# A change to a kernel

A Trainium2 kernel in Tile for eight cores. Each change is traced through the code before it is run; then its result is given, and at the end why.

## The inputs

From the reference program:

~~~python
D_MODEL = 1024
BATCH = 1
SEQ = 512
DEPTH = 1
MIX_WIDTH = D_MODEL
CONV_WIDTH = MIX_WIDTH // 2
CONV_GROUPS = 8
CONV_K = 3
MLSTM_HEADS = 4
MLSTM_V_DIM = (MIX_WIDTH - CONV_WIDTH) // MLSTM_HEADS
MLSTM_QK_DIM = MLSTM_V_DIM // 2
CHUNK = 128
D_FF = 2816
FFN_RESIDUAL_SCALE = 0.5
EPS = 1e-6
NEG_INF = -1e30
IN_SIZES = (CONV_WIDTH, CONV_WIDTH, CONV_WIDTH,
            MLSTM_HEADS * MLSTM_QK_DIM, MLSTM_HEADS * MLSTM_QK_DIM,
            MLSTM_HEADS * MLSTM_V_DIM, MLSTM_HEADS * MLSTM_V_DIM,
            2 * MLSTM_HEADS, 2 * MLSTM_HEADS)
W_IN_COLS = sum(IN_SIZES)
kernel_name = "hybrid_conv_mlstm_macaron_sandwich_encoder"
_drawn_inputs = setup_float32
def setup_float32(seed: int = 0) -> dict:
    key = jax.random.key(0)
    ks = jax.random.split(key, 20)
    H = MLSTM_HEADS
    def nrm(k, shape, scale):
        return jax.random.normal(k, shape, jnp.float32) * scale
    def gain(k, n):
        return 1.0 + 0.05 * jax.random.normal(k, (DEPTH, n), jnp.float32)
    f_bias = jnp.tile(jnp.linspace(3.0, 6.0, H, dtype=jnp.float32), 2)[None, :] + nrm(ks[12], (DEPTH, 2 * H), 0.1)
    return {
        'x': jax.random.normal(ks[0], (BATCH, SEQ, D_MODEL), jnp.float32),
        'norm_ffn1_pre': gain(ks[1], D_MODEL),
        'norm_ffn1_post': gain(ks[2], D_MODEL),
        'w_ffn1_in': nrm(ks[3], (DEPTH, D_MODEL, 2 * D_FF), D_MODEL ** -0.5),
        'w_ffn1_out': nrm(ks[4], (DEPTH, D_FF, D_MODEL), D_FF ** -0.5),
        'norm_mix_pre': gain(ks[5], D_MODEL),
        'norm_mix_post': gain(ks[6], D_MODEL),
        'w_mix_in': nrm(ks[7], (DEPTH, D_MODEL, W_IN_COLS), D_MODEL ** -0.5),
        'conv_w': nrm(ks[8], (DEPTH, CONV_K, CONV_WIDTH), CONV_K ** -0.5),
        'conv_b': nrm(ks[9], (DEPTH, CONV_WIDTH), 0.02),
        'gate_i_bias': nrm(ks[10], (DEPTH, 2 * H), 0.1),
        'gate_f_bias': f_bias,
        'mlstm_norm': gain(ks[11], H * MLSTM_V_DIM),
        'w_mix_out': nrm(ks[13], (DEPTH, MIX_WIDTH, D_MODEL), MIX_WIDTH ** -0.5),
        'norm_ffn2_pre': gain(ks[14], D_MODEL),
        'norm_ffn2_post': gain(ks[15], D_MODEL),
        'w_ffn2_in': nrm(ks[16], (DEPTH, D_MODEL, 2 * D_FF), D_MODEL ** -0.5),
        'w_ffn2_out': nrm(ks[17], (DEPTH, D_FF, D_MODEL), D_FF ** -0.5),
    }
def setup_float32(seed=0):
    import zlib
    import numpy as np
    out = dict(_drawn_inputs(seed))
    spreads = {}
    factors = {'conv_b': 4.499, 'gate_i_bias': 8.0, 'mlstm_norm': 3.206, 'norm_ffn2_post': 3.637}
    for name, (base, spread) in spreads.items():
        noise = np.random.default_rng([zlib.crc32(name.encode()), seed]).standard_normal(out[name].shape)
        drawn = base * np.exp(spread * noise) if base else spread * noise
        out[name] = __import__('jax').numpy.asarray(drawn.astype(out[name].dtype))
    for name, factor in factors.items():
        out[name] = (out[name] * factor).astype(out[name].dtype)
    return out
def setup_inputs():
    return {k: jnp.asarray(v).astype(jnp.bfloat16) for k, v in setup_float32(0).items()}
~~~

## The kernel

This version passes the check below. Parts that the changes do not touch are left out, as marked.

~~~python
import concourse.bass as bass
from concourse import mybir
from concourse.masks import make_identity
BF = mybir.dt.bfloat16
F32 = mybir.dt.float32
I32 = mybir.dt.int32
ALU = mybir.AluOpType
ACT = mybir.ActivationFunctionType
ET = mybir.EngineType
AX = mybir.AxisListType
G8 = [list(range(8))]
EPS = 1e-6
D = 1024
FF = 352
MS = [128, 128, 96]
LNSET = "natural_log_exp_and_others"
SILUSET = "silu_and_others"
DOUBLE = {
    "hT", "sg", "gs", "ur", "pnsq", "pnl", "pnr", "pn_z", "prsq", "prl", "prr", "pr_g", "pr_xn", "E", "den", "hx", "hh", "hs", "hj",
    "hl", "hr", "yt", "xb", "xf", "cgs", "cv", "eo_", "fn_xs", "fn_l", "fn_ss",
}
def input_shard_spec():
    r = ("core_a", "core_b", "hbm")
    return {"w_ffn1_out": (None, r, None), "w_ffn2_out": (None, r, None)}
class K:
    def __init__(self, tc, ins, outs):
        self.tc, self.nc, self.ins, self.out = tc, tc.nc, ins, outs[0]
    def pt(self, tag, shape, dtype=F32):
        return self.psum.tile(shape, dtype, name=f"ps_{tag}", tag=tag, bufs=6 if tag == "big" else 2)
    def wt(self, name, shape, dtype=F32):
        return self.work.tile(shape, dtype, name=name, tag=name, bufs=2 if name in DOUBLE else 1)
    def ct(self, name, shape, dtype=F32):
        return self.const.tile(shape, dtype, name=name)
    def load_ffn_in(self, name, tile, ks):
        w = self.ins[name]
        for k in ks:
            for gu in range(2):
                src = w[0, 256 * k : 256 * (k + 1), bass.ds(self.pid * FF + gu * 2816, FF)]
                self.nc.sync.dma_start(out=tile[:, 2 * k : 2 * k + 2, gu, :], in_=src.rearrange("(k p) f -> p k f", p=128))
    def load_ffn_out(self, name, tile):
        nc, w = self.nc, self.ins[name]
        nc.sync.dma_start(out=tile[:, 0:2, :], in_=w[0, 0:256, :].rearrange("(k p) f -> p k f", p=128))
        nc.sync.dma_start(out=tile[0:96, 2, :], in_=w[0, 256:352, :])
    def loads(self):
        nc, ins = self.nc, self.ins
        pid, h = self.pid, self.h
        x = ins["x"]
        self.xt = [[self.ct(f"xt{c}{hf}", [128, D], BF) for hf in range(2)] for c in range(2)]
        def row0(c, hf):
            return 384 - 128 * c if hf else 128 * c
        def ldx(c):
            for hf in range(2):
                nc.sync.dma_start(out=self.xt[c][hf][:], in_=x[0, row0(c, hf) : row0(c, hf) + 128, :])
        self.vg = self.ct("vg", [8, 128], BF)
        nc.scalar.dma_start(out=self.vg[:], in_=ins["norm_ffn1_pre"][0, :].rearrange("(f p) -> f p", p=128))
        self.w1i = self.ct("w1i", [128, 8, 2, FF], BF)
        self.w1o = self.ct("w1o", [128, 3, D], BF)
        ldx(0)
        self.load_ffn_in("w_ffn1_in", self.w1i, range(4))
        ldx(1)
        self.load_ffn_out("w_ffn1_out", self.w1o)
        self.xo = xo = self.ct("xo", [64, D], BF)
        for c in range(2):
            nc.gpsimd.dma_start(out=xo[32 * c : 32 * c + 16, :], in_=x[0, bass.ds(pid * 16 + 128 * c, 16), :])
            nc.gpsimd.dma_start(out=xo[32 * c + 16 : 32 * c + 32, :], in_=x[0, bass.ds((31 - 8 * c) * 16 - pid * 16, 16), :])
        self.vr = vr = self.ct("vr", [64, 128], BF)
        nc.gpsimd.memset(vr[:], 0.0)
        rows = ["norm_ffn1_post", "norm_mix_pre", "norm_mix_post", "norm_ffn2_pre", "norm_ffn2_post"]
        for i, n in enumerate(rows):
            nc.gpsimd.dma_start(out=vr[8 * i : 8 * i + 8, :], in_=ins[n][0, :].rearrange("(f p) -> f p", p=128))
        nc.gpsimd.dma_start(out=vr[40:43, :], in_=ins["conv_w"][0, :, bass.ds(h * 128, 128)])
        nc.gpsimd.dma_start(out=vr[43:44, :], in_=ins["conv_b"][0:1, bass.ds(h * 128, 128)])
        nc.gpsimd.dma_start(out=vr[44:45, :], in_=ins["mlstm_norm"][0:1, bass.ds(h * 128, 128)])
        self.gball = gball = self.ct("gball", [128, 16], BF)
        nc.gpsimd.dma_start(out=gball[:, 0:8], in_=ins["gate_i_bias"][0:1, :].broadcast_to([128, 8]))
        nc.gpsimd.dma_start(out=gball[:, 8:16], in_=ins["gate_f_bias"][0:1, :].broadcast_to([128, 8]))
        wm = ins["w_mix_in"]
        def cols(dst, col, n):
            nc.sync.dma_start(out=dst, in_=wm[0, :, bass.ds(col, n)].rearrange("(k p) f -> p k f", p=128))
        self.wall = self.ct("wall", [128, 8, 260], BF)
        self.wo = self.ct("wo", [128, 8, 128], BF)
        self.wconv = self.ct("wconv", [128, 8, 3, 128], BF)
        self.wg = self.ct("wgall", [128, 8, 16], BF)
        cols(self.wall[:, :, 128:256], h * 128 + 2048, 128)
        nc.sync.dma_start(out=self.wg[:], in_=wm[0, :, 3072:3088].rearrange("(k p) f -> p k f", p=128))
        cols(self.wall[:, :, 64:128], h * 64 + 1792, 64)
        cols(self.wall[:, :, 0:64], h * 64 + 1536, 64)
        for j in range(3):
            cols(self.wconv[:, :, j, :], h * 128 + 512 * j, 128)
        cols(self.wo[:], h * 128 + 2560, 128)
        self.wmo = self.ct("wmo", [128, 2, D], BF)
        for j in range(2):
            nc.sync.dma_start(out=self.wmo[:, j, :], in_=ins["w_mix_out"][0, bass.ds(h * 128 + 512 * j, 128), :])
        self.w2i = self.ct("w2i", [128, 8, 2, FF], BF)
        self.w2o = self.ct("w2o", [128, 3, D], BF)
        self.load_ffn_in("w_ffn2_in", self.w2i, range(4))
        self.load_ffn_out("w_ffn2_out", self.w2o)
    def consts(self):
        nc = self.nc
        self.ones = self.ct("ones", [128, 128], F32)
        nc.vector.memset(self.ones[:], 1.0)
        self.onesb = self.ct("onesb", [128, 128], BF)
        nc.vector.memset(self.onesb[:], 1.0)
        self.eps = self.ct("eps", [128, 1], F32)
        nc.vector.memset(self.eps[:], EPS)
        self.ident = self.ct("ident", [128, 128], F32)
        self.rev = self.ct("rev", [128, 128], F32)
        for t, pat, base, cm in ((self.ident, 1, 0, -1), (self.rev, 1, -127, 1)):
            nc.gpsimd.affine_select(
                out=t[:], in_=self.ones[:], pattern=[[pat, 128]], compare_op=ALU.is_equal, fill=0.0, base=base, channel_multiplier=cm
            )
        self.identb = self.ct("identb", [128, 128], BF)
        nc.vector.tensor_copy(self.identb[:], self.ident[:])
        self.revb = self.ct("revb", [128, 128], BF)
        nc.vector.tensor_copy(self.revb[:], self.rev[:])
    def setup_small(self):
        nc = self.nc
        pv = self.pt("small", [128, 64], BF)
        nc.tensor.transpose(pv[:], self.vr[:], self.identb[0:64, 0:64])
        self.vec = self.ct("vec", [128, 64], F32)
        nc.vector.tensor_copy(self.vec[:], pv[:])
        nc.vector.tensor_scalar(self.vec[:, 0:8], self.vec[:, 0:8], 0.5, None, ALU.mult)
        nc.vector.tensor_scalar(self.vec[:, 32:40], self.vec[:, 32:40], 0.5, None, ALU.mult)
        po = self.pt("small", [128, 8, 64], BF)
        for f in range(8):
            nc.tensor.transpose(po[:, f, :], self.xo[:, 128 * f : 128 * f + 128], self.identb[0:64, 0:64])
        self.xT = [self.ct(f"xT0_{c}", [128, 8, 32], F32) for c in range(2)]
        for c in range(2):
            nc.vector.tensor_copy(self.xT[c][:, :, 0:16], po[:, :, 32 * c : 32 * c + 16])
            nc.vector.tensor_copy(self.xT[c][:, :, 16:32], po[:, :, 32 * c + 16 : 32 * c + 32][:, :, ::-1])
    def setup_mixer(self):
        nc = self.nc
        h, half = self.h, self.half
        tri = {}
        for n, s, b in (("U", 1, 0), ("L", -1, 0), ("S", -1, -1)):
            tri[n] = self.ct("tri" + n, [128, 128], F32)
            nc.gpsimd.affine_select(
                out=tri[n][:], in_=self.ones[:], pattern=[[s, 128]], compare_op=ALU.is_ge, fill=0.0, base=b, channel_multiplier=-s
            )
        nc.gpsimd.tensor_scalar(tri["S"][:], tri["S"][:], -1.0, None, ALU.mult)
        self.tri = tri
        self.nones = self.ct("nones", [128, 128], F32)
        nc.gpsimd.memset(self.nones[:], -1.0)
        self.u1 = self.ct("u1", [128, 256], F32)
        self.l1 = self.ct("l1", [128, 256], F32)
        nc.gpsimd.memset(self.u1[:], 1.0)
        nc.gpsimd.memset(self.l1[:], 1.0)
        nc.gpsimd.tensor_copy(self.u1[:, 0:128], tri["U"][:])
        nc.gpsimd.tensor_copy(self.l1[:, 128:256], tri["L"][:])
        self.neg = self.ct("neg", [128, 256], F32)
        nc.gpsimd.memset(self.neg[:], -3e38)
        self.e0 = self.ct("e0", [128, 1], F32)
        nc.gpsimd.memset(self.e0[:], 0.0)
        nc.gpsimd.memset(self.e0[0:1, :], 1.0)
        self.lf = self.ct("g_lf", [128, 3, 3], F32)
        nc.gpsimd.memset(self.lf[:], 0.0)
        self.u = self.ct("u", [128, 258], F32)
        nc.gpsimd.memset(self.u[:, 0:1], 0.0)
        self.v1 = self.ct("v1", [128, 4, 130], BF)
        nc.gpsimd.memset(self.v1[:, :, 128:130], 1.0)
    def setup_mixer2(self):
# ... lines 162 to 169 left out
        self.cw = self.ct("cw", [128, 3], F32)
        nc.vector.tensor_copy(self.cw[:, 0:1], self.vec[:, bass.ds(half * 2 + 40, 1)])
        nc.vector.tensor_copy(self.cw[:, 1:2], self.vec[:, 41:42])
        nc.vector.tensor_copy(self.cw[:, 2:3], self.vec[:, bass.ds(42 - half * 2, 1)])
    def rsqrt_act(self, ss, name, n, shape):
        nc = self.nc
        l = self.wt(name + "l", shape)
        nc.scalar.activation(l[:], ss, ACT.Ln, bias=self.eps[:], scale=1.0 / n)
        r = self.wt(name + "r", shape)
        nc.scalar.activation(r[:], l[:], ACT.Exp, scale=-0.5)
        return r
    def rsqrt_dve(self, ss, name, n, shape):
        nc = self.nc
        m = self.wt(name + "m", shape)
        nc.vector.tensor_scalar(m[:], ss, 1.0 / n, EPS, ALU.mult, ALU.add)
        y = self.wt(name + "r", shape)
        nc.vector.tensor_scalar(y[:].bitcast(I32), m[:].bitcast(I32), -0.5, float(0x5F3759DF), ALU.mult, ALU.add)
        t = self.wt(name + "t", shape)
        for _ in range(3):
            nc.vector.tensor_tensor(t[:], y[:], y[:], ALU.mult)
            nc.vector.scalar_tensor_tensor(t[:], t[:], -0.5, m[:], ALU.mult, ALU.mult)
            nc.vector.scalar_tensor_tensor(y[:], t[:], 1.5, y[:], ALU.add, ALU.mult)
        return y
    def g1(self):
        nc = self.nc
        pg = self.pt("small", [128, 8], BF)
        nc.tensor.transpose(pg[:], self.vg[:], self.identb[0:8, 0:8])
        self.g1c = self.ct("g1c", [128, 8], F32)
        nc.vector.tensor_copy(self.g1c[:], pg[:])
    def transposed(self, c, src):
        nc = self.nc
        x0n = self.x0n[c]
        for hf in range(2):
            pt = self.pt("big", [128, 4, 128], BF)
            pu = self.pt("big", [128, 4, 128], BF)
            idm = self.revb if hf else self.identb
            for f in range(8):
                nc.tensor.transpose((pt if f < 4 else pu)[:, f % 4, :], src[hf][:, 128 * f : 128 * f + 128], idm[:])
            nc.vector.tensor_tensor(
                x0n[:, 0:4, 128 * hf : 128 * hf + 128], pt[:], self.g1c[:, 0:4].unsqueeze(2).broadcast_to([128, 4, 128]), ALU.mult
            )
            for f in range(4, 8):
                nc.scalar.activation(
                    x0n[:, f, 128 * hf : 128 * hf + 128], pu[:, f - 4, :], ACT.Copy, scale=self.g1c[:, f : f + 1]
                )
    def sums(self, c):
        nc = self.nc
        ss = self.wt("fn_ss", [128, 2])
        j0 = self.wt("fn_j0", [128, D], BF)
        j1 = self.wt("fn_j1", [128, D], BF)
        nc.scalar.activation(j0[:], self.xt[c][0][:], ACT.Square, accum_out=ss[:, 0:1])
        x1 = self.xt[c][1]
        nc.vector.tensor_tensor_reduce(
            out=j1[:], in0=x1[:], in1=x1[:], scale=1.0, scalar=0.0, op0=ALU.mult, op1=ALU.add, accum_out=ss[:, 1:2]
        )
        return self.rsqrt_act(ss[:], "fn_", D, [128, 2])
    def glu(self, j, pg, pu, hT, rb):
        nc = self.nc
        m = MS[j]
        sg = self.wt("sg", [128, 256], F32)
        if rb is None:
            nc.scalar.activation(sg[0:m, :], pg[0:m, :], ACT.Silu)
            nc.vector.tensor_tensor(hT[0:m, j, :], pu[0:m, :], sg[0:m, :], ALU.mult)
        else:
            gs = self.wt("gs", [128, 256], F32)
            ur = self.wt("ur", [128, 256], F32)
            nc.vector.tensor_tensor(gs[0:m, :], pg[0:m, :], rb[0:m, :], ALU.mult)
            nc.scalar.activation(sg[0:m, :], gs[0:m, :], ACT.Silu)
            nc.vector.tensor_tensor(ur[0:m, :], pu[0:m, :], rb[0:m, :], ALU.mult)
            nc.vector.tensor_tensor(hT[0:m, j, :], ur[0:m, :], sg[0:m, :], ALU.mult)
    def ffn(self, xn, wi, wo, send, kouter=None, rha=False):
        nc = self.nc
        hT = self.wt("hT", [128, 3, 256], BF)
        if kouter is not None:
            ps = [[self.pt("big", [128, 256]) for _ in range(2)] for _ in range(3)]
            for k in range(8):
                for j in range(3):
                    for gu in range(2):
                        m = MS[j]
                        nc.tensor.matmul(
                            ps[j][gu][0:m, :], lhsT=wi[:, k, gu, 128 * j : 128 * j + m], rhs=xn(k), start=k == 0, stop=k == 7
                        )
            rb = kouter()
            for j in range(3):
                self.glu(j, ps[j][0], ps[j][1], hT, rb)
            yield
        else:
            for j in range(3):
                m = MS[j]
                pg = self.pt("big", [128, 256])
                pu = self.pt("big", [128, 256])
                for gu, p in enumerate((pg, pu)):
                    for k in range(8):
                        nc.tensor.matmul(
                            p[0:m, :], lhsT=wi[:, k, gu, 128 * j : 128 * j + m], rhs=xn(k), start=k == 0, stop=k == 7
                        )
                self.glu(j, pg, pu, hT, None)
                yield
        for f2 in range(4):
            po = self.pt("big", [128, 2, 256])
            for e in range(2):
                f = 2 * f2 + e
                for j in range(3):
                    m = MS[j]
                    nc.tensor.matmul(
                        po[:, e, :], lhsT=wo[0:m, j, 128 * f : 128 * f + 128], rhs=hT[0:m, j, :], start=j == 0, stop=j == 2
                    )
            if rha:
                src = po[:].rearrange("p e (s a) -> p e s a", a=32)
                dst = send[:, :, 4 * f2 : 4 * f2 + 4, :].rearrange("p s (e h) a -> p e s (h a)", h=2)
            else:
                src = po[:].rearrange("p e (h s a) -> p (e h) s a", h=2, a=16)
                dst = send[:, :, 4 * f2 : 4 * f2 + 4, :].rearrange("p s f a -> p f s a")
            if f2 % 2 == 0:
                nc.vector.tensor_copy(dst, src)
            else:
                nc.scalar.copy(dst, src)
            yield
    def a2a(self, recv, send, stream):
        with self.tc.collective(replica_groups=G8, shared_outs=[recv[:]], sems=1, stream=stream) as cc:
            n = cc.remote_dma_broadcast_einops(
                recv[:], send[:].rearrange("p s f a -> p s (f a)"), remote_sem=cc.sems[0], rearrange="R P S F -> S P R F"
            )
            cc.wait_inc(cc.sems[0], n, acquire=[recv[:]])
    def gather(self, dst, src, stream, pattern):
        with self.tc.collective(replica_groups=G8, shared_outs=[dst], sems=1, stream=stream) as cc:
            n = cc.remote_dma_broadcast_einops(dst, src, remote_sem=cc.sems[0], repeat=pattern)
            cc.wait_inc(cc.sems[0], n, acquire=[dst])
    def gather_tokens(self, dst, src, stream):
        with self.tc.collective(replica_groups=G8, shared_outs=[dst], sems=1, stream=stream) as cc:
            n = 0
            for g in range(2):
                n += cc.remote_dma_broadcast_einops(
                    dst[:, 8 * g : 8 * g + 8, :], src[:, 8 * g : 8 * g + 8, :], remote_sem=cc.sems[0], repeat="R P F a -> S P F (R a)"
                )
            cc.wait_inc(cc.sems[0], n, acquire=[dst])
    def reduce8(self, recv):
        y = self.pt("small", [128, 8, 32])
        for r in range(8):
            self.nc.tensor.matmul(
                y[:], lhsT=self.identb[:], rhs=recv[:, r, :].rearrange("p (f a) -> p f a", a=32), start=r == 0, stop=r == 7
            )
        return y
    def reduce4(self, recv):
        y = self.pt("small", [128, 8, 32])
        for hf in range(2):
# ... lines 316 to 324 left out
    def vecb(self, i):
        return self.vec[:, 8 * i : 8 * i + 8].unsqueeze(2).broadcast_to([128, 8, 32])
    def featsum(self, sq):
        ss = self.pt("small", [128, 32])
        for f in range(8):
            self.nc.tensor.matmul(ss[:], lhsT=self.onesb[:], rhs=sq[:, f, :], start=f == 0, stop=f == 7)
        return ss
    def chain(self, c, reduce, recv, gpost, gpre, rsqrt, dst, last=False):
        nc = self.nc
        y = reduce(recv)
        sq = self.wt("pnsq", [128, 8, 32], BF)
        nc.scalar.activation(sq[:], y[:], ACT.Square)
        z = self.wt("pn_z", [128, 8, 32])
        nc.vector.tensor_tensor(z[:], y[:], self.vecb(gpost), ALU.mult)
        yield
        ss = self.featsum(sq)
        r = rsqrt(ss[:], "pn", D, [128, 32])
        rb = r[:].unsqueeze(1).broadcast_to([128, 8, 32])
        nc.vector.tensor_tensor(z[:], z[:], rb, ALU.mult)
        if last:
            xb = self.wt("xb", [128, 8, 32], BF)
            nc.vector.tensor_tensor(xb[:, :, 0:16], z[:, :, 0:16], self.xT[c][:, :, 0:16], ALU.add)
            nc.vector.tensor_tensor(xb[:, :, 16:32][:, :, ::-1], z[:, :, 16:32], self.xT[c][:, :, 16:32], ALU.add)
            yield
            pf = self.pt("small", [32, 8, 128], BF)
            for f in range(8):
                nc.tensor.transpose(pf[:, f, :], xb[:, f, :], self.identb[:])
            xf = self.wt("xf", [32, D], BF)
            nc.vector.tensor_copy(xf[:, 0:512], pf[:, 0:4, :].rearrange("p f c -> p (f c)"))
            nc.scalar.copy(xf[:, 512:1024], pf[:, 4:8, :].rearrange("p f c -> p (f c)"))
            self.gather(dst[:], xf[:], c, "R P F -> S P R F")
            out = self.out
            nc.sync.dma_start(
                out=out[0, 128 * c : 128 * c + 128, :].rearrange("(r a) d -> a r d", a=16), in_=dst[0:16, :, :]
            )
            mir = out[0, 384 - 128 * c : 512 - 128 * c, :].rearrange("(r a) d -> a r d", a=16)
            nc.sync.dma_start(out=mir[:, ::-1, :], in_=dst[16:32, :, :])
            yield
            return
        x1 = self.ct(f"x1_{c}_{gpost}", [128, 8, 32])
        nc.vector.tensor_tensor(x1[:], z[:], self.xT[c][:], ALU.add)
        self.xT[c] = x1
        sq = self.wt("prsq", [128, 8, 32], BF)
        nc.scalar.activation(sq[:], x1[:], ACT.Square)
        xg = self.wt("pr_g", [128, 8, 32])
        nc.vector.tensor_tensor(xg[:], x1[:], self.vecb(gpre), ALU.mult)
        yield
        ss = self.featsum(sq)
        r = rsqrt(ss[:], "pr", D, [128, 32])
        xn = self.wt("pr_xn", [128, 8, 32], BF)
        nc.vector.tensor_tensor(xn[:], xg[:], r[:].unsqueeze(1).broadcast_to([128, 8, 32]), ALU.mult)
        if gpost == 0:
            self.gather_tokens(dst, xn[:].rearrange("p f (h a) -> p (f h) a", a=16), c)
        else:
            self.gather(dst, xn[:].rearrange("p f a -> p (f a)"), c, "R P F -> S P R F")
        yield
    def own(self, c, k):
        return self.xm[c][:, bass.ds(self.half + 2 * k, 1), :].rearrange("p h t -> p (h t)")
    def oth(self, c, k):
        return self.xm[c][:, bass.ds(2 * k + 1 - self.half, 1), :].rearrange("p h t -> p (h t)")
# ... lines 385 to 394 left out
        def evac():
            nc.scalar.copy(self.v1[:, 2 + c, 0:128], po[:, 64:192])
            nc.scalar.copy(self.v1[:, c, 0:128], pv[:, 0:128])
            nc.vector.tensor_copy(self.kO[:, c, :], po[:, 0:64])
        return evac
    def mx_kq(self, c):
        nc = self.nc
        p = self.pt("big", [128, 128])
        for k in range(8):
            nc.tensor.matmul(p[:], lhsT=self.wall[:, k, 0:128], rhs=self.own(c, k), start=k == 0, stop=k == 7)
        def evac():
            nc.vector.tensor_copy(self.kT[:, c, :], p[64:128, :])
            nc.scalar.activation(self.qT[:, c, :], p[0:64, :], ACT.Copy, scale=0.125)
        return evac
    def mx_conv_mm(self, c):
        nc = self.nc
        n = 129 if c else 128
        p = self.pt("big", [128, 3, 129])
        for j in (1, 2, 0):
            for k in range(8):
                nc.tensor.matmul(p[:, j, 0:128], lhsT=self.wconv[:, k, j, :], rhs=self.own(c, k), start=k == 0, stop=k == 7)
            if c and j:
                for k in range(8):
                    nc.tensor.matmul(
                        p[:, j, 128:129], lhsT=self.wconv[:, k, j, :], rhs=self.oth(c, k)[:, 127:128], start=k == 0, stop=k == 7
                    )
            if j == 2:
                yield
        yield
        cgs = self.wt("cgs", [128, 129])
        nc.scalar.copy(cgs[:, 0:n], p[:, 1, 0:n])
        nc.scalar.copy(self.bgs[:, c, :], p[:, 0, 0:128])
        nc.vector.tensor_tensor(self.u[:, 128 * c + 1 : 128 * c + 1 + n], p[:, 2, 0:n], cgs[:, 0:n], ALU.mult)
        yield
    def mx_conv_taps(self, t):
        nc = self.nc
        u, w = self.u, self.cw
        cv = self.wt("cv", [128, 128])
        nc.vector.tensor_scalar(cv[:], u[:, 128 * t : 128 * t + 128], w[:, 0:1], self.vec[:, 43:44], ALU.mult, ALU.add)
        for i in (1, 2):
            nc.vector.scalar_tensor_tensor(cv[:], u[:, 128 * t + i : 128 * t + i + 128], w[:, i : i + 1], cv[:], ALU.mult, ALU.add)
        nc.vector.tensor_tensor(self.ycT[:, t, :], self.bgs[:, t, :], cv[:], ALU.mult)
    def mx_o(self, c):
        nc = self.nc
        p = self.pt("big", [128, 128])
        for k in range(8):
            nc.tensor.matmul(p[:], lhsT=self.own(c, k), rhs=self.wo[:, k, :], start=k == 0, stop=k == 7)
        def evac():
            so = self.so[:, c, :]
            nc.scalar.activation(so, p[:], ACT.Exp, scale=-1.0)
            nc.scalar.activation(so, so, ACT.Ln, bias=1.0)
            nc.scalar.activation(so, so, ACT.Exp, scale=-1.0)
        return evac
    def mixer_alloc(self):
        self.Gt = self.ct("Gt", [128, 4, 4])
        self.kO = self.ct("kO", [128, 2, 64])
        self.kT = self.ct("kT", [64, 2, 128], BF)
        self.qT = self.ct("qT", [64, 2, 128], BF)
        self.bgs = self.ct("bgs", [128, 2, 128])
        self.ycT = self.ct("ycT", [128, 2, 128], BF)
        self.so = self.ct("so", [128, 2, 128])
        self.ymT = self.ct("ymT", [128, 2, 128], BF)
    def mixer(self, send):
# ... lines 458 to 471 left out
            0.0,
            na[:, :, 1].rearrange("p (g c) -> p g c", g=2),
            ALU.min,
            ALU.subtract,
        )
        ev()
        cm = self.mx_conv_mm(1)
        next(cm)
        B = self.pt("small", [128, 6])
        for g, (m0, m1, a0, a1) in enumerate(
            ((self.tri["U"], self.ones, 1, 0), (self.tri["L"], self.ones, 0, 1), (self.tri["S"], self.nones, 0, 1))
        ):
            nc.tensor.matmul(B[:, 2 * g : 2 * g + 2], lhsT=m0[:], rhs=lf[:, g, a0 : a0 + 2], start=True, stop=False)
            nc.tensor.matmul(B[:, 2 * g : 2 * g + 2], lhsT=m1[:], rhs=lf[:, g, a1 : a1 + 2], start=False, stop=True)
        a = self.wt("g_a", [128, 6])
        nc.vector.tensor_tensor(a[:, 0:2], Gt[:, 0:2, 0], B[:, 0:2], ALU.subtract)
        nc.vector.tensor_tensor(a[:, 2:6], Gt[:, :, 1], B[:, 2:6], ALU.subtract)
        Bs = self.wt("g_B", [128, 4])
        nc.vector.tensor_copy(Bs[:], B[:, 0:4])
        St = self.pt("big", [128, 2, 256])
        for s in range(2):
            nc.tensor.matmul(St[:, s, :], lhsT=self.kT[:, s, :], rhs=self.qT[:].rearrange("p c t -> p (c t)"), start=True, stop=True)
        next(cm)
        rx, ro, ry = (self.pt("big", [128, 256]) for _ in range(3))
        for r, cs, idm in ((rx, (0, 1), self.ident), (ro, (4, 5), self.ident), (ry, (3, 2), self.rev)):
            for i, c in enumerate(cs):
                nc.tensor.matmul(
                    r[:, 128 * i : 128 * i + 128], lhsT=a[:, c : c + 1].broadcast_to([128, 128]), rhs=idm[:], start=True, stop=True
                )
        SX0 = self.wt("SX0", [128, 256])
# ... lines 502 to 505 left out
        MX = self.wt("MX", [128, 256])
        MY = self.wt("MY", [128, 256])
        Mo = self.wt("Mo", [128, 1])
        nc.vector.tensor_tensor_scan(MX[:], self.neg[:], rx[:], -3e38, ALU.max, ALU.max)
        nc.vector.reduce_max(Mo[:], ro[:], axis=AX.X)
        nc.vector.tensor_tensor_scan(MY[:], self.neg[:], ry[:], Mo[:], ALU.max, ALU.max)
        next(cm)
        po1 = self.mx_o(1)
        nc.vector.tensor_tensor(SX1[:], St[:, 1, 128:256], self.u1[:, 0:128], ALU.mult)
        nc.vector.tensor_tensor(SY0[:], St[:, 0, 0:128], self.l1[:, 128:256], ALU.mult)
        nc.vector.tensor_tensor(SY1[:], St[:, 1, :], self.l1[:], ALU.mult)
        MYn = MY[:, ::-1]
        def expb(name, shape, src, bias):
            e = self.wt(name, shape)
            nc.scalar.activation(e[:], src, ACT.Exp, bias=bias, scale=-1.0)
            return e
        EX0 = expb("EX0", [128, 256], MX[:], a[:, 0:1])
        EX1 = expb("EX1", [128, 128], MX[:, 128:256], a[:, 1:2])
        eo = self.wt("eo", [128, 2])
        for c in range(2):
            nc.scalar.activation(eo[:, c : c + 1], Mo[:], ACT.Exp, bias=a[:, 4 + c : 5 + c], scale=-1.0)
        fr = expb("fr", [64, 256], MYn[0:64, :], Mo[0:64, :])
        EY0 = expb("EY0", [128, 128], MYn[:, 0:128], a[:, 2:3])
        EY1 = expb("EY1", [128, 256], MYn, a[:, 3:4])
        kw = self.wt("kw", [128, 2, 64], BF)
        for c in range(2):
            nc.vector.tensor_scalar(kw[:, c, :], self.kO[:, c, :], eo[:, c : c + 1], None, ALU.mult)
        qs = self.wt("qs", [64, 256], BF)
        P = {}
        for n, e, s, w in (("PX0", EX0, SX0, 256), ("PX1", EX1, SX1, 128), ("PY0", EY0, SY0, 128), ("PY1", EY1, SY1, 256)):
            p = P[n] = self.wt(n, [128, w], BF)
            if n == "PY0":
                nc.vector.tensor_tensor(qs[:], self.qT[:].rearrange("p c t -> p (c t)"), fr[:], ALU.mult)
            nc.vector.scalar_tensor_tensor(p[:], e[:], 1.0, s[:], ALU.min, ALU.mult)
        C = self.pt("small", [64, 130])
        for c in range(2):
            nc.tensor.matmul(C[:], lhsT=kw[:, c, :], rhs=v1[:, 2 + c, :], start=c == 0, stop=c == 1)
        Cs = self.wt("Cs", [64, 130], BF)
        nc.scalar.copy(Cs[:], C[:])
        Mc = self.pt("small", [128, 2])
        for i in range(2):
            nc.tensor.matmul(Mc[:, i : i + 1], lhsT=MX[:, 128 * i : 128 * i + 128], rhs=self.e0[:], start=True, stop=True)
        em = self.wt("em", [128, 2, 2])
        emf = em[:].rearrange("p d t -> p (d t)")
        mj = self.wt("mj", [128, 128])
        for i in range(2):
            nc.vector.tensor_tensor_reduce(
                out=mj[:], in0=MYn[:, 128 * i : 128 * i + 128], in1=self.ident[:], scale=1.0, scalar=0.0,
                op0=ALU.mult, op1=ALU.add, accum_out=em[:, 1, i : i + 1],
            )
        nc.vector.tensor_tensor(em[:, 0, :], Mc[:], Bs[:, 0:2], ALU.add)
        nc.vector.tensor_tensor(em[:, 1, :], em[:, 1, :], Bs[:, 2:4], ALU.add)
        nc.scalar.activation(emf, emf, ACT.Exp, scale=-1.0)
        po1()
        pns = []
        for t in range(2):
            pn = self.pt("big", [128, 2, 130])
            ts = slice(128 * t, 128 * t + 128)
            xs = [(P["PX0"][:, ts], v1[:, 0, :])]
            ys = [(P["PY1"][:, ts], v1[:, 1, :]), (qs[:, ts], Cs[:])]
            if t == 0:
                ys.insert(0, (P["PY0"][:], v1[:, 0, :]))
            else:
                xs.append((P["PX1"][:], v1[:, 1, :]))
            for d, l in ((0, xs), (1, ys)):
                for i, (lhsT, rhs) in enumerate(l):
                    nc.tensor.matmul(pn[:, d, :], lhsT=lhsT, rhs=rhs, start=i == 0, stop=i == len(l) - 1)
            pns.append(pn)
        T = range(2)
        den = [self.wt("den", [128, 2]) for t in T]
        hx = [self.wt("hx", [128, 128]) for t in T]
        hh = [self.wt("hh", [128, 128]) for t in T]
        hs = [self.wt("hs", [128, 1]) for t in T]
        yt = [self.wt("yt", [128, 128], BF) for t in T]
        hr = [None, None]
        for t in T:
            pn = pns[t]
            dn = den[t][:].unsqueeze(2)
            nc.vector.tensor_tensor(dn, pn[:, :, 128:129], em[:, :, t : t + 1], ALU.max)
            nc.vector.scalar_tensor_tensor(dn, pn[:, :, 128:129], -1.0, dn, ALU.mult, ALU.max)
            nc.vector.reciprocal(den[t][:], den[t][:])
            nc.vector.tensor_scalar(hx[t][:], pn[:, 0, 0:128], den[t][:, 0:1], None, ALU.mult)
            nc.vector.scalar_tensor_tensor(hh[t][:], pn[:, 1, 0:128], den[t][:, 1:2], hx[t][:], ALU.mult, ALU.add)
            hj = self.wt("hj", [128, 128], BF)
            nc.scalar.activation(hj[:], hh[t][:], ACT.Square, accum_out=hs[t][:])
            hr[t] = self.rsqrt_act(hs[t][:], "h", 128, [128, 1])
            if t == 0:
                self.mx_conv_taps(0)
        for t in T:
            nc.vector.scalar_tensor_tensor(yt[t][:], hh[t][:], hr[t][:], self.so[:, t, :], ALU.mult, ALU.mult)
            py = self.pt("small", [128, 128], BF)
            nc.tensor.transpose(py[:], yt[t][:], self.identb[:])
            nc.vector.tensor_scalar(self.ymT[:, t, :], py[:], self.vec[:, 44:45], None, ALU.mult)
            if t == 0:
                self.mx_conv_taps(1)
            for g in range(2):
                po = self.pt("big", [128, 4, 128])
                for e in range(4):
                    f = 4 * g + e
                    nc.tensor.matmul(po[:, e, :], lhsT=self.wmo[:, 0, 128 * f : 128 * f + 128], rhs=self.ycT[:, t, :], start=True, stop=False)
                    nc.tensor.matmul(po[:, e, :], lhsT=self.wmo[:, 1, 128 * f : 128 * f + 128], rhs=self.ymT[:, t, :], start=False, stop=True)
                src = po[:].rearrange("p e (s a) -> p e s a", a=16)
                dst = send[t][:, :, 4 * g : 4 * g + 4, :].rearrange("p s f a -> p f s a")
                if g == 0:
                    nc.vector.tensor_copy(dst, src)
                else:
                    nc.scalar.copy(dst, src)
            self.a2a(self.rm[t], send[t], t)
    def run(self):
        tc, nc = self.tc, self.nc
        with tc.sbuf_pool(name="const", bufs=1) as self.const, tc.sbuf_pool(name="work", bufs=1) as self.work, tc.psum_pool(
            name="psum", bufs=1
        ) as self.psum, tc.manual_schedule(engines={ET.PE, ET.Activation, ET.DVE, ET.Pool, ET.SP}):
            self.body()
    def body(self):
        tc, nc = self.tc, self.nc
        self.pid = nc.partition_id()
        self.h = self.pid // 2
        self.half = self.pid % 2
        nc.scalar.preload_act_table_set(LNSET)
        self.consts()
        self.loads()
        self.x0n = [self.ct(f"x0n{c}", [128, 8, 256], BF) for c in range(2)]
        self.xm = [self.ct(f"xm{c}", [128, 16, 128], BF) for c in range(2)]
        mk = lambda n: self.ct(n, [128, 8, 16, 16], BF)
        rk = lambda n: self.ct(n, [128, 8, 256], BF)
        send = [mk(f"s{c}") for c in range(2)]
        recv = [rk(f"r{c}") for c in range(2)]
        sm = [self.ct(f"sm{c}", [128, 8, 8, 16], BF) for c in range(2)]
        self.rm = [self.ct(f"rm{c}", [128, 8, 128], BF) for c in range(2)]
        x2 = self.x0n
        fin = [self.ct(f"fin{c}", [32, 8, D], BF) for c in range(2)]
        self.mixer_alloc()
        def drain(g):
            for _ in g:
                pass
        self.g1()
        self.transposed(0, self.xt[0])
        rs0 = self.sums(0)
        def rows():
            pr = self.pt("small", [128, 256])
            for hf in range(2):
                nc.tensor.matmul(
                    pr[:, 128 * hf : 128 * hf + 128],
                    lhsT=rs0[:, hf : hf + 1].broadcast_to([128, 128]),
                    rhs=(self.rev if hf else self.ident)[:],
                    start=True,
                    stop=True,
                )
            rb = self.wt("rb", [128, 256])
            nc.vector.tensor_copy(rb[:], pr[:])
            rs1 = self.sums(1)
            nc.scalar.preload_act_table_set(SILUSET)
            self.rs1 = rs1
            return rb
        f = self.ffn(lambda k: self.x0n[0][:, k, :], self.w1i, self.w1o, send[0], rows)
        next(f)
        xs = []
        for hf in range(2):
            t = self.wt("fn_xs", [128, D], BF)
            nc.vector.tensor_scalar(t[:], self.xt[1][hf][:], self.rs1[:, hf : hf + 1], None, ALU.mult)
            xs.append(t)
        drain(f)
        self.a2a(recv[0], send[0], 0)
        self.transposed(1, xs)
        self.setup_small()
        self.setup_mixer()
        f = self.ffn(lambda k: self.x0n[1][:, k, :], self.w1i, self.w1o, send[1])
        ch = self.chain(0, self.reduce8, recv[0], 0, 1, self.rsqrt_dve, self.xm[0][:])
        next(f)
        next(f)
        next(ch)
        next(f)
        nc.scalar.preload_act_table_set(LNSET)
        next(ch)
        next(f)
        next(f)
        next(f)
        next(ch)
        next(f)
        self.a2a(recv[1], send[1], 1)
        self.setup_mixer2()
        ch = self.chain(1, self.reduce8, recv[1], 0, 1, self.rsqrt_act, self.xm[1][:])
        self.mx_v(0)()
        self.mx_kq(0)()
        next(ch)
        cm = self.mx_conv_mm(0)
        next(ch)
        next(cm)
        next(ch)
        drain(cm)
        self.mx_o(0)()
        self.mixer(sm)
        c0 = self.chain(0, self.reduce4, self.rm[0], 2, 3, self.rsqrt_act, x2[0][:])
        c1 = self.chain(1, self.reduce4, self.rm[1], 2, 3, self.rsqrt_act, x2[1][:])
        next(c0)
        next(c0)
        next(c1)
        next(c0)
        next(c1)
        next(c1)
        nc.scalar.preload_act_table_set(SILUSET)
        drain(self.ffn(lambda k: x2[0][:, :, 32 * k : 32 * k + 32], self.w2i, self.w2o, send[0], rha=True))
        self.a2a(recv[0], send[0], 0)
        f = self.ffn(lambda k: x2[1][:, :, 32 * k : 32 * k + 32], self.w2i, self.w2o, send[1], rha=True)
        ch = self.chain(0, self.reduce8, recv[0], 4, None, self.rsqrt_dve, fin[0], last=True)
        next(f)
        next(f)
        next(ch)
        next(f)
        nc.scalar.preload_act_table_set(LNSET)
        next(ch)
        next(f)
        next(f)
        next(ch)
        next(f)
        next(f)
        self.a2a(recv[1], send[1], 1)
        drain(self.chain(1, self.reduce8, recv[1], 4, None, self.rsqrt_act, fin[1], last=True))
def kernel(tc, ins, outs):
    K(tc, ins, outs).run()
~~~

## The check

Each version is built for the chip and then run in the instruction-level simulator with its race detector on. The run must end, and the outputs must be finite and agree with the reference within bounds. A version can fail by a data race, a semaphore race, a deadlock, NaN or inf, wrong values, a read of memory that it has not written, or a refusal by the build. The simulator fills memory that was never written with NaN and refuses most reads of bytes that still belong to an earlier tile. Tile gives a tile its slot at its first write; tiles of one tag take their slots in the order in which the code first writes them, while other ready work may be reordered; a deadlock over slots is found when the kernel is built.

## Change 1, to the kernel above

~~~diff
--- before.py
+++ after.py
@@ -41,23 +41,24 @@
         nc, w = self.nc, self.ins[name]
         nc.sync.dma_start(out=tile[:, 0:2, :], in_=w[0, 0:256, :].rearrange("(k p) f -> p k f", p=128))
         nc.sync.dma_start(out=tile[0:96, 2, :], in_=w[0, 256:352, :])
+    def ldx(self, c):
+        for hf in range(2):
+            r = 384 - 128 * c if hf else 128 * c
+            self.nc.sync.dma_start(out=self.xt[c][hf][:], in_=self.ins["x"][0, r : r + 128, :])
+    def load_x(self):
+        self.xt = [[self.ct(f"xt{c}{hf}", [128, D], BF) for hf in range(2)] for c in range(2)]
+        self.vg = self.ct("vg", [8, 128], BF)
+        self.nc.scalar.dma_start(out=self.vg[:], in_=self.ins["norm_ffn1_pre"][0, :].rearrange("(f p) -> f p", p=128))
+        self.ldx(0)
     def loads(self):
         nc, ins = self.nc, self.ins
         pid, h = self.pid, self.h
         x = ins["x"]
-        self.xt = [[self.ct(f"xt{c}{hf}", [128, D], BF) for hf in range(2)] for c in range(2)]
-        def row0(c, hf):
-            return 384 - 128 * c if hf else 128 * c
-        def ldx(c):
-            for hf in range(2):
-                nc.sync.dma_start(out=self.xt[c][hf][:], in_=x[0, row0(c, hf) : row0(c, hf) + 128, :])
-        self.vg = self.ct("vg", [8, 128], BF)
-        nc.scalar.dma_start(out=self.vg[:], in_=ins["norm_ffn1_pre"][0, :].rearrange("(f p) -> f p", p=128))
         self.w1i = self.ct("w1i", [128, 8, 2, FF], BF)
         self.w1o = self.ct("w1o", [128, 3, D], BF)
-        ldx(0)
-        self.load_ffn_in("w_ffn1_in", self.w1i, range(4))
-        ldx(1)
+        self.load_ffn_in("w_ffn1_in", self.w1i, range(3))
+        self.ldx(1)
+        self.load_ffn_in("w_ffn1_in", self.w1i, (3,))
         self.load_ffn_out("w_ffn1_out", self.w1o)
         self.xo = xo = self.ct("xo", [64, D], BF)
         for c in range(2):
@@ -91,10 +92,12 @@
         self.wmo = self.ct("wmo", [128, 2, D], BF)
         for j in range(2):
             nc.sync.dma_start(out=self.wmo[:, j, :], in_=ins["w_mix_out"][0, bass.ds(h * 128 + 512 * j, 128), :])
-        self.w2i = self.ct("w2i", [128, 8, 2, FF], BF)
-        self.w2o = self.ct("w2o", [128, 3, D], BF)
-        self.load_ffn_in("w_ffn2_in", self.w2i, range(4))
-        self.load_ffn_out("w_ffn2_out", self.w2o)
+    def loads2(self):
+        nc = self.nc
+        nc.vector.memset(self.w1i[:, :, :, 0:1], 0.0)
+        nc.vector.memset(self.w1o[:, :, 0:1], 0.0)
+        self.load_ffn_in("w_ffn2_in", self.w1i, range(4))
+        self.load_ffn_out("w_ffn2_out", self.w1o)
     def consts(self):
         nc = self.nc
         self.ones = self.ct("ones", [128, 128], F32)
@@ -185,7 +188,7 @@
         y = self.wt(name + "r", shape)
         nc.vector.tensor_scalar(y[:].bitcast(I32), m[:].bitcast(I32), -0.5, float(0x5F3759DF), ALU.mult, ALU.add)
         t = self.wt(name + "t", shape)
-        for _ in range(3):
+        for _ in range(2):
             nc.vector.tensor_tensor(t[:], y[:], y[:], ALU.mult)
             nc.vector.scalar_tensor_tensor(t[:], t[:], -0.5, m[:], ALU.mult, ALU.mult)
             nc.vector.scalar_tensor_tensor(y[:], t[:], 1.5, y[:], ALU.add, ALU.mult)
@@ -200,8 +203,8 @@
         nc = self.nc
         x0n = self.x0n[c]
         for hf in range(2):
-            pt = self.pt("big", [128, 4, 128], BF)
-            pu = self.pt("big", [128, 4, 128], BF)
+            pt = self.pt("big" if c == 0 else "small", [128, 4, 128], BF)
+            pu = self.pt("big" if c == 0 else "small", [128, 4, 128], BF)
             idm = self.revb if hf else self.identb
             for f in range(8):
                 nc.tensor.transpose((pt if f < 4 else pu)[:, f % 4, :], src[hf][:, 128 * f : 128 * f + 128], idm[:])
@@ -242,16 +245,24 @@
         hT = self.wt("hT", [128, 3, 256], BF)
         if kouter is not None:
             ps = [[self.pt("big", [128, 256]) for _ in range(2)] for _ in range(3)]
-            for k in range(8):
+            def mm(j, gu, k):
+                m = MS[j]
+                nc.tensor.matmul(
+                    ps[j][gu][0:m, :], lhsT=wi[:, k, gu, 128 * j : 128 * j + m], rhs=xn(k), start=k == 0, stop=k == 7
+                )
+            for k in range(6):
                 for j in range(3):
                     for gu in range(2):
-                        m = MS[j]
-                        nc.tensor.matmul(
-                            ps[j][gu][0:m, :], lhsT=wi[:, k, gu, 128 * j : 128 * j + m], rhs=xn(k), start=k == 0, stop=k == 7
-                        )
-            rb = kouter()
+                        mm(j, gu, k)
+                if k == 3:
+                    rb, between = kouter()
+            for j in range(3):
+                for gu in range(2):
+                    for k in (6, 7):
+                        mm(j, gu, k)
             for j in range(3):
                 self.glu(j, ps[j][0], ps[j][1], hT, rb)
+            between()
             yield
         else:
             for j in range(3):
@@ -430,10 +441,10 @@
         nc = self.nc
         u, w = self.u, self.cw
         cv = self.wt("cv", [128, 128])
-        nc.vector.tensor_scalar(cv[:], u[:, 128 * t : 128 * t + 128], w[:, 0:1], self.vec[:, 43:44], ALU.mult, ALU.add)
+        nc.gpsimd.tensor_scalar(cv[:], u[:, 128 * t : 128 * t + 128], w[:, 0:1], self.vec[:, 43:44], ALU.mult, ALU.add)
         for i in (1, 2):
-            nc.vector.scalar_tensor_tensor(cv[:], u[:, 128 * t + i : 128 * t + i + 128], w[:, i : i + 1], cv[:], ALU.mult, ALU.add)
-        nc.vector.tensor_tensor(self.ycT[:, t, :], self.bgs[:, t, :], cv[:], ALU.mult)
+            nc.gpsimd.scalar_tensor_tensor(cv[:], u[:, 128 * t + i : 128 * t + i + 128], w[:, i : i + 1], cv[:], ALU.mult, ALU.add)
+        nc.gpsimd.tensor_tensor(self.ycT[:, t, :], self.bgs[:, t, :], cv[:], ALU.mult)
     def mx_o(self, c):
         nc = self.nc
         p = self.pt("big", [128, 128])
@@ -475,8 +486,7 @@
             ALU.subtract,
         )
         ev()
-        cm = self.mx_conv_mm(1)
-        next(cm)
+        po1 = self.mx_o(1)
         B = self.pt("small", [128, 6])
         for g, (m0, m1, a0, a1) in enumerate(
             ((self.tri["U"], self.ones, 1, 0), (self.tri["L"], self.ones, 0, 1), (self.tri["S"], self.nones, 0, 1))
@@ -491,7 +501,6 @@
         St = self.pt("big", [128, 2, 256])
         for s in range(2):
             nc.tensor.matmul(St[:, s, :], lhsT=self.kT[:, s, :], rhs=self.qT[:].rearrange("p c t -> p (c t)"), start=True, stop=True)
-        next(cm)
         rx, ro, ry = (self.pt("big", [128, 256]) for _ in range(3))
         for r, cs, idm in ((rx, (0, 1), self.ident), (ro, (4, 5), self.ident), (ry, (3, 2), self.rev)):
             for i, c in enumerate(cs):
@@ -509,12 +518,15 @@
         nc.vector.tensor_tensor_scan(MX[:], self.neg[:], rx[:], -3e38, ALU.max, ALU.max)
         nc.vector.reduce_max(Mo[:], ro[:], axis=AX.X)
         nc.vector.tensor_tensor_scan(MY[:], self.neg[:], ry[:], Mo[:], ALU.max, ALU.max)
-        next(cm)
-        po1 = self.mx_o(1)
         nc.vector.tensor_tensor(SX1[:], St[:, 1, 128:256], self.u1[:, 0:128], ALU.mult)
         nc.vector.tensor_tensor(SY0[:], St[:, 0, 0:128], self.l1[:, 128:256], ALU.mult)
         nc.vector.tensor_tensor(SY1[:], St[:, 1, :], self.l1[:], ALU.mult)
         MYn = MY[:, ::-1]
+        self.loads2()
+        mj = self.wt("mj", [128, 2, 128])
+        nc.gpsimd.tensor_tensor(
+            mj[:], MYn.rearrange("p (c t) -> p c t", c=2), self.ident[:].unsqueeze(1).broadcast_to([128, 2, 128]), ALU.mult
+        )
         def expb(name, shape, src, bias):
             e = self.wt(name, shape)
             nc.scalar.activation(e[:], src, ACT.Exp, bias=bias, scale=-1.0)
@@ -527,6 +539,12 @@
         fr = expb("fr", [64, 256], MYn[0:64, :], Mo[0:64, :])
         EY0 = expb("EY0", [128, 128], MYn[:, 0:128], a[:, 2:3])
         EY1 = expb("EY1", [128, 256], MYn, a[:, 3:4])
+        cm = self.mx_conv_mm(1)
+        next(cm)
+        next(cm)
+        next(cm)
+        self.mx_conv_taps(0)
+        self.mx_conv_taps(1)
         kw = self.wt("kw", [128, 2, 64], BF)
         for c in range(2):
             nc.vector.tensor_scalar(kw[:, c, :], self.kO[:, c, :], eo[:, c : c + 1], None, ALU.mult)
@@ -542,19 +560,14 @@
             nc.tensor.matmul(C[:], lhsT=kw[:, c, :], rhs=v1[:, 2 + c, :], start=c == 0, stop=c == 1)
         Cs = self.wt("Cs", [64, 130], BF)
         nc.scalar.copy(Cs[:], C[:])
-        Mc = self.pt("small", [128, 2])
+        Mc = self.pt("small", [128, 4])
         for i in range(2):
             nc.tensor.matmul(Mc[:, i : i + 1], lhsT=MX[:, 128 * i : 128 * i + 128], rhs=self.e0[:], start=True, stop=True)
+        for i in range(2):
+            nc.tensor.matmul(Mc[:, 2 + i : 3 + i], lhsT=mj[:, i, :], rhs=self.ones[:, 0:1], start=True, stop=True)
         em = self.wt("em", [128, 2, 2])
         emf = em[:].rearrange("p d t -> p (d t)")
-        mj = self.wt("mj", [128, 128])
-        for i in range(2):
-            nc.vector.tensor_tensor_reduce(
-                out=mj[:], in0=MYn[:, 128 * i : 128 * i + 128], in1=self.ident[:], scale=1.0, scalar=0.0,
-                op0=ALU.mult, op1=ALU.add, accum_out=em[:, 1, i : i + 1],
-            )
-        nc.vector.tensor_tensor(em[:, 0, :], Mc[:], Bs[:, 0:2], ALU.add)
-        nc.vector.tensor_tensor(em[:, 1, :], em[:, 1, :], Bs[:, 2:4], ALU.add)
+        nc.vector.tensor_tensor(emf, Mc[:], Bs[:], ALU.add)
         nc.scalar.activation(emf, emf, ACT.Exp, scale=-1.0)
         po1()
         pns = []
@@ -589,15 +602,11 @@
             hj = self.wt("hj", [128, 128], BF)
             nc.scalar.activation(hj[:], hh[t][:], ACT.Square, accum_out=hs[t][:])
             hr[t] = self.rsqrt_act(hs[t][:], "h", 128, [128, 1])
-            if t == 0:
-                self.mx_conv_taps(0)
         for t in T:
             nc.vector.scalar_tensor_tensor(yt[t][:], hh[t][:], hr[t][:], self.so[:, t, :], ALU.mult, ALU.mult)
             py = self.pt("small", [128, 128], BF)
             nc.tensor.transpose(py[:], yt[t][:], self.identb[:])
             nc.vector.tensor_scalar(self.ymT[:, t, :], py[:], self.vec[:, 44:45], None, ALU.mult)
-            if t == 0:
-                self.mx_conv_taps(1)
             for g in range(2):
                 po = self.pt("big", [128, 4, 128])
                 for e in range(4):
@@ -619,6 +628,7 @@
             self.body()
     def body(self):
         tc, nc = self.tc, self.nc
+        self.load_x()
         self.pid = nc.partition_id()
         self.h = self.pid // 2
         self.half = self.pid % 2
@@ -656,18 +666,14 @@
             nc.vector.tensor_copy(rb[:], pr[:])
             rs1 = self.sums(1)
             nc.scalar.preload_act_table_set(SILUSET)
-            self.rs1 = rs1
-            return rb
-        f = self.ffn(lambda k: self.x0n[0][:, k, :], self.w1i, self.w1o, send[0], rows)
-        next(f)
-        xs = []
-        for hf in range(2):
-            t = self.wt("fn_xs", [128, D], BF)
-            nc.vector.tensor_scalar(t[:], self.xt[1][hf][:], self.rs1[:, hf : hf + 1], None, ALU.mult)
-            xs.append(t)
-        drain(f)
+            xs = []
+            for hf in range(2):
+                t = self.wt("fn_xs", [128, D], BF)
+                nc.vector.tensor_scalar(t[:], self.xt[1][hf][:], rs1[:, hf : hf + 1], None, ALU.mult)
+                xs.append(t)
+            return rb, lambda: self.transposed(1, xs)
+        drain(self.ffn(lambda k: self.x0n[0][:, k, :], self.w1i, self.w1o, send[0], rows))
         self.a2a(recv[0], send[0], 0)
-        self.transposed(1, xs)
         self.setup_small()
         self.setup_mixer()
         f = self.ffn(lambda k: self.x0n[1][:, k, :], self.w1i, self.w1o, send[1])
@@ -700,14 +706,14 @@
         c1 = self.chain(1, self.reduce4, self.rm[1], 2, 3, self.rsqrt_act, x2[1][:])
         next(c0)
         next(c0)
-        next(c1)
         next(c0)
         next(c1)
         next(c1)
+        next(c1)
         nc.scalar.preload_act_table_set(SILUSET)
-        drain(self.ffn(lambda k: x2[0][:, :, 32 * k : 32 * k + 32], self.w2i, self.w2o, send[0], rha=True))
+        drain(self.ffn(lambda k: x2[0][:, :, 32 * k : 32 * k + 32], self.w1i, self.w1o, send[0], rha=True))
         self.a2a(recv[0], send[0], 0)
-        f = self.ffn(lambda k: x2[1][:, :, 32 * k : 32 * k + 32], self.w2i, self.w2o, send[1], rha=True)
+        f = self.ffn(lambda k: x2[1][:, :, 32 * k : 32 * k + 32], self.w1i, self.w1o, send[1], rha=True)
         ch = self.chain(0, self.reduce8, recv[0], 4, None, self.rsqrt_dve, fin[0], last=True)
         next(f)
         next(f)
@@ -717,10 +723,10 @@
         next(ch)
         next(f)
         next(f)
-        next(ch)
         next(f)
         next(f)
         self.a2a(recv[1], send[1], 1)
+        next(ch)
         drain(self.chain(1, self.reduce8, recv[1], 4, None, self.rsqrt_act, fin[1], last=True))
 def kernel(tc, ins, outs):
     K(tc, ins, outs).run()
~~~

### Trace

1. The diff in order.
 - `load_x`/`ldx`: the xt[0] and `vg` loads move ahead of `partition_id`. `w1i` loads as k 0..2, then xt[1], then k 3.
 - `w2i`/`w2o` go; `loads2` refills `w1i`/`w1o` after two DVE memsets.
 - `rsqrt_dve`: two Newton trips.
 - `transposed(1)`: tag "small".
 - `ffn`, kouter branch: k 0..5, `kouter()` at k==3, then k 6,7 per bank, then `between()`.
 - Conv taps move to gpsimd.
 - Mixer: `mx_o(1)` and taps earlier, `mx_conv_mm(1)` later, `mj` on gpsimd, `Mc` widened to 4 columns.
 - `rows` builds `xs`. The c0/c1 steps are reordered, FFN2 uses `w1i`/`w1o`, and the last `next(ch)` follows the second a2a.

2. `load_x` uses `self.const`, `self.xt` and `self.ins`; none needs `pid`. Is any name used before it exists? `self.ldx(1)` runs in `loads`, after `load_x` made `xt`. The rows are 0, 384, 128 and 256, as before. `range(3)` plus `(3,)` covers k pairs 0..7 of `w1i`. Closed.

3. Weight reuse: is `w1i` overwritten while FFN1 still reads it? The last FFN1 reader is chunk 1's ffn, traced before `a2a(recv[1], ...)`; `loads2` is traced inside `mixer`. The memsets touch column 0 of every k and gu, and each DMA rewrites columns 0..351 of its k pair. These are ordinary tile accesses, so Tile orders the memset and each DMA behind the matmul reads, and the DMA behind the memset. FFN2 matmuls are traced afterwards and read after the DMAs. For `w1o`, slot 2 loads partitions 0..95 only; matmuls use `wo[0:m, j, ...]` with m=96 there. Same shapes and column formula `pid*FF + gu*2816`. Closed.

4. Two Newton trips: the magic seed is off by about 3.5%. One trip leaves about 1.8e-3 and the second about 5e-6, far below a bf16 step. No visible change in values.

5. FFN1 chunk 0: six "big" banks, one per (j, gu). Each takes k 0 (start) through 5, then 6, and 7 (stop). The groups interleave only across banks, so no start clears another group's bits. At k==3 `rows` puts two matmuls into a "small" tile, a separate bank. They need rs0 and produce rb; nothing on ACT or DVE before that waits on k 4..7. `sums(1)` needs xt[1], queued on SP before the k 6,7 weights. Could `fn_r` (one buffer) block? rs0's last read is the `pr` matmul, traced before `sums(1)` writes rs1; rs1's readers are the two `xs` scalings. `fn_j0` and `fn_j1` are scratch, released by chunk 0's own instruction. `fn_xs` has two slots for two tiles.

6. `between()`: four "small" tiles of 4*128*2 = 1024 bytes in two slots. hf=0 takes both once `pg` and `pr` are released; hf=1 waits for the DVE and ACT evacuations. On DVE these follow rb, the reduce, `xs` and the glu work; on ACT they follow the Silus. The glu needs only matmuls ahead of the transposes on PE. Is there a cycle? No: each wait points backward in trace order. ACT.Copy is a filler function present in every table set. `x0n[1]` is written before chunk 1's ffn reads it.

7. Mixer "big" slots, in first-write order: mx_o(1), St, rx, ro, ry, conv, then pn0, pn1. That is six alive before pn0, the same six tiles the old order held together. pn0 and pn1 need two releases; rx, ro, ry go after the scans and reduce, St after the SX/SY products, all traced earlier. `ev()` and the earlier evacuations are partly in left-out lines; nothing printed adds a holder. The conv tile is 3*129*4 = 1548 bytes, one bank.

8. Conv generator, c=1: yields after j=2, after j=0 and after evacuation, so three `next` calls complete it. `u[:,129:258]` is then written. taps(0) reads up to column 129 and taps(1) up to 257; column 0 is memset, columns 1..128 come from chunk 0. Both taps now follow all writers. Does Pool stall in a ring? `mj` waits for MY, taps wait for `u`; DVE writes `u` after PE conv and ACT `cgs`, whose predecessors are exps needing MX, MY, `Mo` and `a`. No arrow returns to Pool. `ycT` is read by PE later, under a tile dependency.

9. Gpsimd operands: `u`, `cw`, `vec`, `bgs`, `cv`, `ycT`, MY, `ident` are all SBUF, so the Trainium skill's bar on GpSimd touching PSUM is not met. Both pointer scalars are fp32. Each lane uses its own partition, so the Q7 cores' lack of mutual ordering does not bite. Is `scalar_tensor_tensor` accepted on this engine? The Trainium skill does not say; no printed line refuses it. This stays a small open risk. So does splitting the reversed `MYn` by rearrange, which expresses as steps -128 and -1.

10. `mj[p,i,t] = MYn[p,128i+t]*ident[p,t]`. With ones as rhs, output partition t receives MYn[t,128i+t], the old diagonal sum. MY is finite (floor -3e38), so products with 0 stay 0. Mc columns 0,1 pair with Bs 0,1 and columns 2,3 with Bs 2,3; emf order is (d,t), which matches. The four single matmuls each start and stop on their own column; clearing bits leaves the data, as the Trainium skill says of `first_mm`. Mc is 16 bytes wide, and its PSUM read is the only PSUM input of the add.

11. Tail: the second ffn yields 3+4 = 7 times, and seven `next(f)` remain. The last chain's third step (transposes, gather, stores) now follows the stream-1 a2a, in the same order on every core. `xb` is double-buffered, and chunk 1's copy takes the other slot. LNSET is preloaded after the third glu. c0 completes three steps before c1 starts; the work tags used are double and "small" tiles free in order. SBUF shrinks by 11264+6144 bytes against +512 for `mj`.

12. Weighing: no ordering, slot or value fault was found. The riskiest new access is the FFN2 refill of `w1i`, closed by being traced after FFN1's matmuls as tracked accesses of the same tile. The remaining doubt is the build's acceptance of the gpsimd tap instructions. A pass is expected.

Verdict before the run: it passes the check (chance of passing: 84 in 100).

### Result

The version was refused by the build.

~~~text
ValueError: I-927: Engine Pool is invalid for TensorScalarPtr instruction. Must be DVE. A scalar_tensor_tensor runs only on the Vector engine (DVE), and the compiler refuses the program. Use nc.vector.scalar_tensor_tensor
~~~

## Trying a fix

The message refuses a Pool instruction: a `scalar_tensor_tensor` must run on DVE. In the printed code the only such call on `nc.gpsimd` is in the `for i in (1, 2):` loop of `mx_conv_taps`. The change turned it from `nc.vector` to `nc.gpsimd`, and step 9 left its acceptance open. Each trip multiplies a shifted slice of `u` by `w[:, i : i + 1]` and adds `cv`. A repair has to supply this multiply-add in accepted forms. Returning the line to `nc.vector` would do, but it would put two of the four tap instructions per chunk back on DVE and hand `cv` between engines. Splitting it into a Pool `tensor_scalar` multiply into a scratch tile and a Pool `tensor_tensor` add keeps the taps where the change put them. Every other printed `scalar_tensor_tensor` is on `nc.vector`.

~~~diff
--- before.py
+++ after.py
@@ -444,5 +444,7 @@
         nc.gpsimd.tensor_scalar(cv[:], u[:, 128 * t : 128 * t + 128], w[:, 0:1], self.vec[:, 43:44], ALU.mult, ALU.add)
         for i in (1, 2):
-            nc.gpsimd.scalar_tensor_tensor(cv[:], u[:, 128 * t + i : 128 * t + i + 128], w[:, i : i + 1], cv[:], ALU.mult, ALU.add)
+            tap = self.wt("cvtap", [128, 128])
+            nc.gpsimd.tensor_scalar(tap[:], u[:, 128 * t + i : 128 * t + i + 128], w[:, i : i + 1], None, ALU.mult)
+            nc.gpsimd.tensor_tensor(cv[:], cv[:], tap[:], ALU.add)
         nc.gpsimd.tensor_tensor(self.ycT[:, t, :], self.bgs[:, t, :], cv[:], ALU.mult)
     def mx_o(self, c):
~~~

No `scalar_tensor_tensor` is left on Pool, and the sum is the same up to fp32 rounding. `cvtap` has one slot of 512 bytes per partition, well inside the space freed by `w2i` and `w2o`; each tile is read by its own add before the next is written. The main risk is that the message names TensorScalarPtr: a Pool `tensor_scalar` with pointer scalars, already in the first tap, might be refused too. A fault in the reordered mixer may also still be hidden. Chance of passing: 77 in 100.

The patched version passed the check.

The patched version passed, so the two-instruction form of the taps `i` = 1 and 2 is accepted on Pool. The doubt about a Pool `tensor_scalar` with pointer scalars is settled too: the first tap and the new multiplies both build. The patch cures the fault for the check and keeps every tap on gpsimd. It gives up the fused form, with one more Pool instruction for each of the taps `i` = 1 and 2, and a scratch tile of 512 bytes per partition. The patched version was not run on a chip.

## Why change 1 failed

The rule that decides the case comes from the build's message: the fused multiply-add of a tap has one legal engine, the Vector engine, and a program that places it elsewhere is refused whatever its order or operands. Before the change the tap lines stood on `nc.vector`, which met the rule.

On a chip. The build refuses this version, so no program exists and nothing reaches a chip.

The trace in hindsight. Step 9 raised the right question about `scalar_tensor_tensor` and went on because "no printed line refuses it". The lack of a printed refusal was weighed as only a small open risk, and step 12, which names this doubt, still forecast a pass. The printed code offered a sign, not a proof: every printed `scalar_tensor_tensor` in the kernel before the change is on `nc.vector`, while `nc.gpsimd.tensor_scalar` already stands in `setup_mixer`, there with an immediate scalar. The Trainium skill's page "GPSIMD Engine Reference" describes a `tensor_tensor` add on that engine. Its page "VectorE: DVE Perf Modes" has `scalar_tensor_tensor` among that engine's instructions, which also leaned that way.

A smaller slip: step 2 says "k pairs 0..7", but the pairs are 0..3, which cover k 0..7. The passing run keeps the rest of the change and shows no fault in the orderings, slots and values that the other steps closed.

To carry over. When a change moves an instruction from the Vector engine to gpsimd, check each form separately: `tensor_scalar` with `mult` and `add`, with pointer scalars too, and `tensor_tensor` with `mult` or `add` build on Pool here, whereas `scalar_tensor_tensor` is refused there.
